# A change to a kernel

A Trainium2 kernel in Tile. Each change is traced through the code before it is run; then its result is given, and at the end why.

## The inputs

From the reference program:

~~~python
D_MODEL = 1024
BATCH = 1
SEQ = 1024
DEPTH = 1
CHUNK = 64
D_SHORT = D_MODEL
D_CONF = D_MODEL
SHORT_K = 3
CONF_K = 31
D_FF = -(-8 * D_MODEL // (3 * 256)) * 256
N_MOD = 6
EPS = 1e-6
LN_EPS = 1e-5
SPLITS = (D_SHORT, 2 * D_SHORT, 3 * D_SHORT,
          3 * D_SHORT + D_CONF, 3 * D_SHORT + 2 * D_CONF,
          3 * D_SHORT + 2 * D_CONF + D_MODEL)
D_IN = 3 * D_SHORT + 2 * D_CONF + 2 * D_MODEL
kernel_name = 'hybrid_shortconv_conformer_gated_block'
_drawn_inputs = setup_inputs
def setup_inputs(seed: int = 0) -> dict:
    key = jax.random.key(seed)
    ks = jax.random.split(key, 20)
    n = jax.random.normal
    d = D_MODEL
    return {
        'x': n(ks[0], (BATCH, SEQ, d), jnp.float32),
        'c': n(ks[1], (BATCH, d), jnp.float32),
        'w_ada': n(ks[2], (DEPTH, d, N_MOD * d), jnp.float32) * (0.5 * d ** -0.5),
        'b_ada': n(ks[3], (DEPTH, N_MOD * d), jnp.float32) * 0.02,
        'norm_mix_g': 1.0 + 0.05 * n(ks[4], (DEPTH, d), jnp.float32),
        'w_in': n(ks[5], (DEPTH, d, D_IN), jnp.float32) * d ** -0.5,
        'conv_short_w': n(ks[6], (DEPTH, SHORT_K, D_SHORT), jnp.float32) * SHORT_K ** -0.5,
        'w_short_out': n(ks[7], (DEPTH, D_SHORT, d), jnp.float32) * D_SHORT ** -0.5,
        'conv_conf_w': n(ks[8], (DEPTH, CONF_K, D_CONF), jnp.float32) * CONF_K ** -0.5,
        'conv_conf_b': n(ks[9], (DEPTH, D_CONF), jnp.float32) * 0.02,
        'conf_ln_g': 1.0 + 0.05 * n(ks[10], (DEPTH, D_CONF), jnp.float32),
        'conf_ln_b': n(ks[11], (DEPTH, D_CONF), jnp.float32) * 0.02,
        'w_conf_out': n(ks[12], (DEPTH, D_CONF, d), jnp.float32) * D_CONF ** -0.5,
        'w_o': n(ks[13], (DEPTH, d, d), jnp.float32) * d ** -0.5,
        'norm_ffn_g': 1.0 + 0.05 * n(ks[14], (DEPTH, d), jnp.float32),
        'w_ffn_in': n(ks[15], (DEPTH, d, 2 * D_FF), jnp.float32) * d ** -0.5,
        'w_ffn_out': n(ks[16], (DEPTH, D_FF, d), jnp.float32) * D_FF ** -0.5,
        'final_norm_g': 1.0 + 0.05 * n(ks[17], (d,), jnp.float32),
    }
def setup_inputs(seed=0):
    import zlib
    import numpy as np
    out = dict(_drawn_inputs(seed))
    spreads = {}
    factors = {'norm_mix_g': 3.012,
     'conv_conf_b': 25.169,
     'conf_ln_g': 46.514,
     'conf_ln_b': 64.0,
     'norm_ffn_g': 4.231}
    for name, (base, spread) in spreads.items():
        noise = np.random.default_rng([zlib.crc32(name.encode()), seed]).standard_normal(out[name].shape)
        drawn = base * np.exp(spread * noise) if base else spread * noise
        out[name] = __import__('jax').numpy.asarray(drawn.astype(out[name].dtype))
    for name, factor in factors.items():
        out[name] = (out[name] * factor).astype(out[name].dtype)
    return out
~~~

## The kernel

This version passes the check below.

~~~python
from contextlib import ExitStack
import numpy as np
import concourse.bass as bass
import concourse.tile as tile
from concourse import mybir
from concourse._compat import with_exitstack
F32 = mybir.dt.float32
F32R = mybir.dt.float32r
AF = mybir.ActivationFunctionType
ALU = mybir.AluOpType
P = 128
D = 1024
T = 1024
H = 512
KC = D // P
DFF = 2816
FC = DFF // P
SK = 3
CK = 31
EPS = 1e-6
LN_EPS = 1e-5
V_GMIX, V_GFFN, V_GFIN, V_LNG, V_LNB, V_CB = (8 * i for i in range(6))
V_SW = 48
V_CW = V_SW + SK * KC
V_ADA = V_CW + CK * KC
NV = V_ADA + 48
ADA_ORDER = [b for k in range(KC) for b in (8 + k, k)] + list(range(16, 48))
LEAD = 7
X1_AT = 2
AHEAD = 2
EARLY = 6
RL_AT = 2
NORM_AT = 2
LAG = 2
POOL_LAST = (0, 3, 5)
PRODUCTS = "1265734"
GROUP, GROUPS = 3, 3
REST = 2 * GROUP * GROUPS
PIECES = [(0, 512), (512, 256), (768, 256)]
FILL = 392
@with_exitstack
def block_kernel(ctx: ExitStack, tc: tile.TileContext, xT, c, vecs, ada, w_first, w_cols,
                 w_short, w_conf, w_o, w_fi, w_fo, w_last, outT):
    nc = tc.nc
    def pool(name, bufs, **kw):
        return ctx.enter_context(tc.tile_pool(name=name, bufs=bufs, **kw))
    def open_pool(name, bufs, stack=None, **kw):
        p = tc.tile_pool(name=name, bufs=bufs, reuse_waits="tile", **kw)
        return p, (stack.enter_context(p) if stack else p.__enter__())
    def close(*pools):
        for p, _ in reversed(pools):
            p.__exit__(None, None, None)
    cp = pool("const", 1)
    fill = pool("fill", 1)
    tp = pool("t", 58)
    rawp = pool("raw", 3)
    whp = pool("wh", 3)
    wlp = pool("wl", 3)
    psp = pool("ps", 8, space=bass.MemoryType.PSUM)
    dram = pool("scratch", 1, space=bass.MemoryType.DRAM)
    phase_0 = [open_pool("pc", 2, side="right")]
    phase_1 = [open_pool(n, b) for n, b in (("gs", 6), ("uc", 9))]
    pcp, gsp, ucp = (p for _, p in phase_0 + phase_1)
    def ps_tile(name):
        return psp.tile([P, H], F32, tag="ps", name=name)
    def hl_tile(name, dt=F32R):
        return tp.tile([P, H], dt, tag="t", name=name)
    def s_tile(name, dt=F32):
        return hl_tile(name, dt)
    def g_tile(name):
        return gsp.tile([P, H], F32, tag="gs", name=name)
    def f32(t):
        return t.bitcast(F32)
    halves = (slice(0, H), slice(H, T))
    nc.gpsimd.memset(fill.tile([P, FILL], F32, name="fill"), 0.0)
    vec = cp.tile([P, NV], F32, name="vec")
    cs = cp.tile([P, D], F32, name="cs")
    ones = cp.tile([P, P], F32, name="ones")
    nc.vector.memset(ones, 1.0)
    eps1 = cp.tile([P, 1], F32, name="eps1")
    nc.vector.memset(eps1, EPS)
    eps2 = cp.tile([P, 1], F32, name="eps2")
    nc.vector.memset(eps2, LN_EPS)
    mod = cp.tile([P, 48], F32, name="mod")
    aff1 = cp.tile([P, KC], F32, name="aff1")
    aff2 = cp.tile([P, KC], F32, name="aff2")
    def col(base, k):
        return vec[:, base + k : base + k + 1]
    def modc(i):
        return mod[:, i : i + 1]
    raws = [rawp]
    def raw_tile(n=1024):
        raws.append(raws.pop(0))
        return raws[-1].tile([P, 1024], F32, tag="raw", name="raw")[:, :n]
    def load(src, n=1024):
        raw = raw_tile(n)
        nc.sync.dma_start(raw, src)
        return raw
    def weights(src, n=1024, after=(), lo_engine=nc.vector):
        return split_w(load(src, n), n, after, lo_engine)
    def split_w(raw, n, after=(), lo_engine=nc.vector):
        wh = whp.tile([P, 1024], F32R, tag="wh", name="wh")[:, :n]
        wl = wlp.tile([P, 1024], F32R, tag="wl", name="wl")[:, :n]
        with ExitStack() as order:
            for ins in after:
                order.enter_context(tc.issue_after(ins))
            nc.scalar.copy(wh, raw)
            lo_engine.tensor_tensor(wl, raw, f32(wh), ALU.subtract)
        return wh, wl
    n_lead = (KC - LEAD // 2) * 2 + 3 * KC + KC - 1
    plan = [(w_first[k], LEAD * P) for k in range(KC)]
    plan += [(w_cols[i], 1024) for i in range(n_lead)]
    plan += [(w_short[k], 1024) for _ in range(2) for k in range(KC)]
    plan += [(w_cols[n_lead + i], 1024) for i in range(KC)]
    plan += [(w[k], 1024) for w in (w_conf, w_o) for _ in range(2) for k in range(KC)]
    ready = []
    def next_w(ahead=AHEAD):
        fetch(ahead + 1)
        return ready.pop(0)
    def fetch(n):
        while plan and len(ready) < n:
            unit = plan.pop(0)
            ready.append(unit() if callable(unit) else weights(*unit))
    def modulation(i, raw=None):
        b = ADA_ORDER[i]
        if raw is None:
            raw = load(ada[i])
        else:
            nc.sync.dma_start(raw, ada[i])
        nc.vector.tensor_tensor_reduce(
            out=raw, in0=raw, in1=cs, scale=1.0, scalar=col(V_ADA, b),
            op0=ALU.mult, op1=ALU.add, accum_out=modc(b),
        )
    def affine(dst, k, sc, g):
        nc.vector.scalar_tensor_tensor(
            out=dst[:, k : k + 1], in0=modc(sc + k), scalar=1.0, in1=col(g, k),
            op0=ALU.add, op1=ALU.mult,
        )
    def mm3(outs, wsl, w, xs, first, last, again=False):
        wh, wl = w[0][:, wsl], w[1][:, wsl]
        for ps, (xh, xl) in zip(outs, xs):
            nc.tensor.matmul(ps, wh, xh, start=first, stop=False, skip_group_check=again)
            nc.tensor.matmul(ps, wh, xl, start=False, stop=False, skip_group_check=again)
        for ps, (xh, _) in zip(outs, xs):
            mm3.ins = nc.tensor.matmul(ps, wl, xh, start=False, stop=last, skip_group_check=again).ins
    def col_block(w, act, hs, name):
        outs = [ps_tile(f"{name}{h}") for h in hs]
        for k in range(KC):
            mm3(outs, slice(k * P, k * P + P), w, [act[k][h] for h in hs], k == 0, k == KC - 1)
        return outs
    def split(src, tile_of, name):
        hi, lo = tile_of(name + "h", dt=F32R), tile_of(name + "l", dt=F32R)
        nc.scalar.copy(hi, src)
        split.ins = nc.vector.tensor_tensor(lo, src, f32(hi), ALU.subtract).ins
        return hi, lo
    def rstd_start(ss, eps, name, n=H, tile_of=g_tile):
        r, t = tile_of(name + "r")[:, :n], tile_of(name + "t")[:, :n]
        ss = ss[:, :n]
        nc.scalar.activation(t, ss, AF.Ln, bias=eps)
        exp = nc.scalar.activation(r, t, AF.Exp, scale=-0.5)
        return ss, eps, r, t, exp.ins
    def rstd_end(ss, eps, r, t, exp):
        nc.vector.scalar_tensor_tensor(out=t, in0=r, scalar=-0.5, in1=r, op0=ALU.mult, op1=ALU.mult)
        nc.vector.scalar_tensor_tensor(out=t, in0=ss, scalar=eps, in1=t, op0=ALU.add, op1=ALU.mult)
        nc.vector.scalar_tensor_tensor(out=r, in0=t, scalar=1.5, in1=r, op0=ALU.add, op1=ALU.mult)
        return r
    def rstd(*args):
        return rstd_end(*rstd_start(*args))
    def load_ln(ins):
        with tc.issue_after(ins):
            nc.scalar.activation(cp.tile([P, 1], F32, name="ln"), ones[:, :1], AF.Ln)
    def modulate(src, r, scale, shift, name):
        begin = nc.vector.scalar_tensor_tensor(out=src, in0=src, scalar=scale, in1=r, op0=ALU.mult, op1=ALU.mult)
        hi, lo = hl_tile(name + "h"), hl_tile(name + "l")
        act = nc.scalar.activation(hi, src, AF.Identity, bias=shift)
        last = nc.vector.scalar_tensor_tensor(
            out=lo, in0=src, scalar=shift, in1=f32(hi), op0=ALU.add, op1=ALU.subtract
        )
        modulate.ins = begin.ins, act.ins, last.ins
        return hi, lo
    def first_operands(act, n=2):
        return [(next_w(), act(k)) for k in range(n)]
    def row_blocks(act, n, name, ops=(), unit=lambda k: next_w()):
        outs = [ps_tile(f"{name}{o}") for o in range(n)]
        ops = list(ops)
        for k in range(KC):
            if k == len(ops):
                xs = act(k)
                ops.append((unit(k), xs))
            if k == KC - 2:
                continue
            for o in range(n):
                for kk in range(KC - 2, KC) if k == KC - 1 else (k,):
                    w, xs = ops[kk]
                    mm3([outs[o]], slice(o * P, o * P + P), w, [xs], kk == 0, kk == KC - 1)
        return outs
    x = {}
    def squares_x(h):
        for k in range(KC):
            x[k, h] = s_tile(f"x{k}{h}")
            nc.sync.dma_start(x[k, h], xT[k, :, halves[h]])
            sq = g_tile("sq")
            nc.scalar.activation(sq, x[k, h], AF.Square, scale=1.0 / 32.0)
            if k == 0:
                acc = sq
            else:
                eng = nc.gpsimd if h else nc.vector
                eng.tensor_tensor(acc, acc, sq, ALU.add)
        return acc
    def norm_start(acc, name, n=H, tile_of=g_tile):
        ss = ps_tile("ss")
        nc.tensor.matmul(ss[:, :n], ones, acc, start=True, stop=True)
        return rstd_start(ss, eps1, name, n, tile_of)
    u = []
    gb_dram = dram.tile([KC, 2, P, H], F32, name="gb_dram")
    def glu(j, h, gl, vc):
        if h == 0:
            t = ucp.tile([P, T + CK - 1], F32, tag="uc", name=f"u{j}")
            nc.gpsimd.memset(t[:, : CK - 1], 0.0)
            u.append(t)
        sig = g_tile("sig")
        nc.scalar.activation(sig, gl, AF.Sigmoid)
        nc.vector.tensor_tensor(u[j][:, CK - 1 + h * H : CK - 1 + (h + 1) * H], vc, sig, ALU.mult)
    def gate_b(j, h, gb):
        sig = g_tile("sig")
        nc.scalar.activation(sig, gb, AF.Sigmoid)
        nc.scalar.dma_start(gb_dram[j, h], sig)
    hT = [[None, None] for _ in range(KC)]
    rx_0 = rstd_end(*norm_start(squares_x(0), "rx0"))
    nc.sync.dma_start(cs, c.to_broadcast([P, D]))
    nc.sync.dma_start(vec, vecs)
    silu = nc.scalar.activation(cs, cs, AF.Silu)
    load_ln(silu.ins)
    def lead_w(k):
        return weights(w_first[k], LEAD * P, modulate.ins[:1], nc.gpsimd if k > X1_AT + 2 else nc.vector)
    def act_x(k, h):
        nonlocal rx_1
        if h == 0:
            with ExitStack() as after:
                if k:
                    after.enter_context(tc.issue_after(modulate.ins[0]))
                for i in range(2 * k, 2 * k + 2):
                    modulation(i, ucp.tile([P, T + CK - 1], F32, tag="uc", name="ada")[:, :D])
            affine(aff1, k, 8, V_GMIX)
        hT[k][h] = modulate(x[k, h], rx_1 if h else rx_0, aff1[:, k : k + 1], modc(k), f"h{k}{h}")
        if h == 0:
            if k == X1_AT:
                rx_1 = squares_x(1)
            elif k == X1_AT + 2:
                with tc.issue_after(mm3.ins), tc.issue_after(modulate.ins[1]):
                    rx_1 = norm_start(rx_1, "rx1")
            elif k == X1_AT + 3:
                with tc.issue_after(modulate.ins[2]):
                    rx_1 = rstd_end(*rx_1)
        return hT[k][h]
    rx_1 = None
    for h in range(2):
        lead = row_blocks(lambda k: act_x(k, h), LEAD, "lead", **({} if h else {"unit": lead_w}))
        for j in range(LEAD // 2):
            glu(j, h, lead[2 * j], lead[2 * j + 1])
        gate_b(0, h, lead[-1])
    def next_cols(name):
        return col_block(next_w(), hT, (0, 1), name)
    for j in range(LEAD // 2, KC):
        gl = next_cols("gl")
        vc = next_cols("vc")
        for h in range(2):
            glu(j, h, gl[h], vc[h])
    q = {}
    for j in range(KC):
        cc = next_cols("cc")
        vs = next_cols("vs")
        p = pcp.tile([P, T + SK - 1], F32, tag="pc", name="p")
        nc.gpsimd.memset(p[:, : SK - 1], 0.0)
        for h in range(2):
            c_sb = g_tile("c_sb")
            nc.scalar.copy(c_sb, cc[h])
            nc.vector.tensor_tensor(p[:, SK - 1 + h * H : SK - 1 + (h + 1) * H], vs[h], c_sb, ALU.mult)
        bs = next_cols("bs")
        for h in range(2):
            cv = s_tile(f"q{j}{h}")
            for s in range(SK):
                src = p[:, h * H + s : h * H + s + H]
                wt = col(V_SW + s * KC, j)
                if s == 0:
                    nc.vector.tensor_scalar(cv, src, wt, None, ALU.mult)
                else:
                    nc.vector.scalar_tensor_tensor(out=cv, in0=src, scalar=wt, in1=cv, op0=ALU.mult, op1=ALU.add)
            nc.vector.tensor_tensor(cv, bs[h], cv, ALU.mult)
            q[j, h] = cv
    for j in range(1, KC):
        gb = next_cols("gb")
        for h in range(2):
            gate_b(j, h, gb[h])
    cv = []
    def conv(j):
        a = ucp.tile([P, T + CK - 1], F32, tag="uc", name=f"cv{j}")[:, :T]
        nc.vector.tensor_scalar(a, u[j][:, :T], col(V_CW, j), col(V_CB, j), ALU.mult, ALU.add)
        for s in range(1, CK):
            nc.vector.scalar_tensor_tensor(
                out=a, in0=u[j][:, s : s + T], scalar=col(V_CW + s * KC, j), in1=a, op0=ALU.mult, op1=ALU.add
            )
        cv.append(a)
    def ln_mean():
        tot = pcp.tile([P, T + SK - 1], F32, tag="pc", name="tot")[:, :T]
        nc.vector.tensor_tensor(tot, cv[0], cv[1], ALU.add)
        for j in range(2, KC):
            nc.vector.tensor_tensor(tot, tot, cv[j], ALU.add)
        nc.vector.tensor_scalar(tot, tot, 1.0 / D, None, ALU.mult)
        mu = pcp.tile([P, T + SK - 1], F32, tag="pc", name="mu")[:, :T]
        for h in range(2):
            mps = ps_tile("mu")
            nc.tensor.matmul(mps, ones, tot[:, halves[h]], start=True, stop=True)
            nc.scalar.copy(mu[:, halves[h]], mps)
        return mu
    def ln_squares():
        sqs = [None, None]
        for j in range(KC):
            nc.vector.tensor_tensor(cv[j], cv[j], mu, ALU.subtract)
            for h in range(2):
                sq = g_tile("sq")
                nc.scalar.activation(sq, cv[j][:, halves[h]], AF.Square, scale=1.0 / 32.0)
                if j == 0:
                    sqs[h] = sq
                else:
                    nc.vector.tensor_tensor(sqs[h], sqs[h], sq, ALU.add)
        return sqs
    def ln_rstd(sqs):
        rl = []
        for h in range(2):
            vps = ps_tile("var")
            nc.tensor.matmul(vps, ones, sqs[h], start=True, stop=True)
            rl.append(rstd(vps, eps2, f"rl{h}"))
        return rl
    for j in range(EARLY):
        conv(j)
    ma = {}
    ops = ()
    begun = []
    def act_a(k, h):
        xs = split(q[k, h], s_tile, "qs")
        begun.append(split.ins)
        return xs
    for h in range(2):
        ya = row_blocks(lambda k: act_a(k, h), KC, "ya", ops)
        if h == 0:
            ops = first_operands(lambda k: act_a(k, 1))
        for o in range(KC):
            ma[o, h] = s_tile(f"ma{o}{h}")
            nc.scalar.copy(ma[o, h], ya[o])
        if h == 0:
            with tc.issue_after(begun[0]):
                for j in range(EARLY, KC):
                    conv(j)
    mu = ln_mean()
    sqs = ln_squares()
    for j in range(KC):
        ga = next_cols("ga")
        for h in range(2):
            sig = g_tile("sig")
            nc.scalar.activation(sig, ga[h], AF.Sigmoid)
            nc.vector.tensor_tensor(ma[j, h], ma[j, h], sig, ALU.mult)
        if j == RL_AT:
            rl = ln_rstd(sqs)
        for i in range(16 + 4 * j, min(20 + 4 * j, 40)):
            modulation(i)
    for k in range(KC):
        affine(aff2, k, 32, V_GFFN)
    close(*phase_0)
    raws[:] = [rawp] * 3 + [open_pool("raw_b", 2, side="right", stack=ctx)[1]] * 2
    def act_b(k, h):
        z = cv[k][:, halves[h]]
        nc.vector.tensor_tensor(z, z, rl[h], ALU.mult)
        nc.scalar.activation(z, z, AF.Silu, bias=col(V_LNB, k), scale=col(V_LNG, k))
        return split(z, s_tile, "zs")
    mg = [[None, None] for _ in range(KC)]
    def join(o, h, g):
        nc.vector.tensor_tensor(g, g, ma[o, h], ALU.add)
        mg[o][h] = split(g, hl_tile, f"mg{o}{h}")
    ops = ()
    for h in range(2):
        yb = row_blocks(lambda k: act_b(k, h), KC, "yb", ops)
        if h == 0:
            ops = first_operands(lambda k: act_b(k, 1))
        gs = []
        for o in range(KC):
            g = g_tile("gb")
            nc.gpsimd.dma_start(g, gb_dram[o, h])
            nc.vector.tensor_tensor(g, yb[o], g, ALU.mult)
            gs.append(g)
            if o >= 4:
                join(o - 4, h, gs[o - 4])
        for o in range(KC - 4, KC):
            join(o, h, gs[o])
    x1 = [None] * KC
    x1_dram = [dram.tile([P, T], F32, name=f"x1_dram{j}") for j in range(KC)]
    def mix(j, h):
        xr = g_tile("xr")
        nc.gpsimd.dma_start(xr, xT[j, :, halves[h]])
        (o,) = col_block(next_w(), mg, (h,), "mix")
        if h == 0:
            x1[j] = ucp.tile([P, T + CK - 1], F32, tag="uc", name=f"x1{j}")[:, :T]
        dst = x1[j][:, halves[h]]
        nc.vector.scalar_tensor_tensor(out=dst, in0=o, scalar=modc(16 + j), in1=xr, op0=ALU.mult, op1=ALU.add)
        nc.gpsimd.dma_start(x1_dram[j][:, halves[h]], dst)
        sq = nc.scalar.activation(xr, dst, AF.Square, scale=1.0 / 32.0)
        if j == KC - 1:
            load_ln(sq.ins)
        if j == 0:
            sums[h] = xr
        else:
            nc.vector.tensor_tensor(sums[h], sums[h], xr, ALU.add)
    def h2_of(k, h, r2, hi_lo=None):
        t = x1[k][:, halves[h]]
        nc.vector.scalar_tensor_tensor(out=t, in0=t, scalar=aff2[:, k : k + 1], in1=r2, op0=ALU.mult, op1=ALU.mult)
        if hi_lo:
            hi, lo = hi_lo
            nc.scalar.activation(hi, t, AF.Identity, bias=modc(24 + k))
            nc.vector.scalar_tensor_tensor(
                out=lo, in0=t, scalar=modc(24 + k), in1=f32(hi), op0=ALU.add, op1=ALU.subtract
            )
        nc.scalar.activation(t, t, AF.Identity, bias=modc(24 + k))
        return t
    def t_pair(name):
        return hl_tile(name + "h"), hl_tile(name + "l")
    def t_split(src, hi, lo, lo_engine=nc.vector):
        nc.scalar.copy(hi, src)
        lo_engine.tensor_tensor(lo, src, f32(hi), ALU.subtract)
    def minus(out, a, b):
        nc.vector.scalar_tensor_tensor(out=out, in0=a, scalar=-1.0, in1=b, op0=ALU.mult, op1=ALU.subtract)
    ts = {m: [None] * (KC // 2) for m in PRODUCTS}
    KH = KC // 2
    def norm_2_first():
        r2 = rstd_end(*norm_start(sums[0], "r2"))
        for k in range(KC):
            ts["12"[k // KH]][k % KH] = hl = t_pair(f"h2{k}")
            h2_of(k, 0, r2, hl)
    def norm_2_last(r2):
        r2 = rstd_end(*r2)
        t2 = []
        for k in range(KH):
            h2_of(k, 1, r2)
            b22 = h2_of(k + KH, 1, r2)
            b11, b12 = (x1[k][:, s] for s in halves)
            nc.vector.tensor_tensor(b11, b11, b12, ALU.subtract)
            t2.append(hl_tile("t2", dt=F32))
            minus(t2[k], b11, b22)
            ts["6"][k] = t_pair("t2")
            t_split(t2[k], *ts["6"][k])
        for k in range(KH):
            ts["5"][k] = t_pair("t1")
            t_split(x1[k][:, halves[0]], *ts["5"][k])
        for k in range(KH):
            b12, b22 = x1[k][:, halves[1]], x1[k + KH][:, halves[1]]
            nc.vector.tensor_tensor(b12, b22, b12, ALU.subtract)
            ts["7"][k] = t_pair("t3")
            t_split(b12, *ts["7"][k])
        for k in range(KH):
            ts["3"][k] = t_pair("b22")
            t_split(x1[k + KH][:, halves[1]], *ts["3"][k], nc.gpsimd)
        for k in range(KH):
            b21 = x1[k + KH][:, halves[0]]
            minus(b21, t2[k], b21)
            ts["4"][k] = t_pair("t4")
            t_split(b21, *ts["4"][k])
    def dual_units(mats, n, early=False):
        a = {}
        def get(*blocks):
            for b in blocks:
                a[b] = load(mats[("11", "12", "21", "22").index(b)], n)
        def unit(m):
            if early:
                get(*{"1": ("11",), "2": ("12",), "6": ("21", "22", "11"), "3": ("12",), "4": ("22",)}.get(m, ()))
            elif m == "1":
                get("11", "12", "21", "22")
            if m in "12":
                return split_w(a["1" + m], n)
            if m == "6":
                a["s1"] = a["22"] if early else raw_tile(n)
                nc.vector.tensor_tensor(a["s1"], a["21"], a["22"], ALU.add)
                nc.vector.tensor_tensor(a["21"], a["21"], a["11"], ALU.add)
                nc.vector.tensor_tensor(a["11"], a["11"], a["s1"], ALU.add)
            elif m == "3":
                nc.vector.tensor_tensor(a["12"], a["12"], a["11"], ALU.add)
            return split_w(a[{"6": "11", "5": "s1", "7": "21", "3": "12", "4": "22"}[m]], n)
        return {m: (lambda m=m: unit(m)) for m in PRODUCTS}
    def product(banks, m, t, evac=None, between=None):
        w = next_w()
        b = {"1": "x", "6": "x", "7": "x", "4": "x", "2": "y", "5": "z", "3": "z"}[m]
        n = len(t)
        for p in range(2):
            if m in "125":
                banks[b, p] = ps_tile(b)
            ps = banks[b, p]
            for k in range(n):
                c0 = (p * n + k) * P
                mm3([ps], slice(c0, c0 + P), w, [t[k]], m in "125" and k == 0, k == n - 1, m in "6734")
            if evac:
                evac(p, m, ps)
            if between and p == 0:
                between()
    sums = {}
    for h in range(2):
        for j in range(KC):
            mix(j, h)
            if h == 1 and j == 0:
                norm_2_first()
    N_IN = FC // 2
    in_units = [dual_units([w_fi[d, m] for m in range(4)], 1024, d < 2) for d in range(N_IN)]
    in_order = [(d, m) for d in range(2) for m in "12"] + [(d, m) for d in range(2) for m in PRODUCTS[2:]]
    in_order += [(d, m) for d in range(2, N_IN) for m in PRODUCTS]
    plan += [in_units[d][m] for d, m in in_order]
    ha = {}
    in_banks = [{} for _ in range(N_IN)]
    def in_evac(d):
        def evac(p, m, ps):
            f = 2 * d + p
            if m in "165":
                ha[f, m] = t = gip.tile([P, H], F32, tag="g", name="g" + m)
                nc.scalar.copy(t, ps)
            elif m == "2":
                nc.vector.tensor_tensor(ha[f, "1"], ps, ha[f, "1"], ALU.add)
            elif m == "7":
                t = ha[f, "5"]
                nc.vector.tensor_tensor(t, ps, t, ALU.add)
                nc.scalar.activation(t, t, AF.Silu, scale=-1.0)
            elif m == "3":
                t = ha[f, "6"]
                nc.vector.tensor_tensor(t, ps, t, ALU.add)
                nc.vector.tensor_tensor(t, t, ha[f, "5"], ALU.mult)
            else:
                t = gip.tile([P, H], F32, tag="g", name="g4")
                nc.scalar.activation(t, ps, AF.Silu, scale=-1.0)
                nc.vector.tensor_tensor(t, t, ha[f, "1"], ALU.mult)
                ha[f, "4"] = t
        return evac
    hid_dram = {}
    def store(key, src):
        s = stagep.tile([P, T], F32R, tag="stage", name="stage")
        t_split(src, s[:, :H], s[:, H:])
        hid_dram[key] = dram.tile([P, T], F32R, name="hid" + "_".join(map(str, key)))
        nc.gpsimd.dma_start(hid_dram[key], s)
    def hid_set(d):
        (b11, b12), (b21, b22) = ((ha[2 * d + p, "4"], ha[2 * d + p, "6"]) for p in range(2))
        if 2 * d >= REST:
            for p, half in enumerate(((b11, b12), (b21, b22))):
                for h in range(2):
                    store((2 * d + p, h), half[h])
            return
        store((d, "1"), b11)
        store((d, "2"), b21)
        t2 = gip.tile([P, H], F32, tag="g", name="t2")
        nc.vector.tensor_tensor(b11, b11, b12, ALU.subtract)
        minus(t2, b11, b22)
        store((d, "6"), t2)
        store((d, "5"), b11)
        nc.vector.tensor_tensor(b12, b22, b12, ALU.subtract)
        store((d, "7"), b12)
        store((d, "3"), b22)
        minus(b21, t2, b21)
        store((d, "4"), b21)
    def t_load(key):
        hl = t_pair("t")
        for t, s in zip(hl, halves):
            nc.gpsimd.dma_start(t, hid_dram[key][:, s])
        return hl
    to = {}
    def group_load(g, m):
        to[g, m] = [t_load((g * GROUP + i, m)) for i in range(GROUP)]
    def in_product(d, m):
        product(in_banks[d], m, ts[m], in_evac(d))
        if d == N_IN - 1:
            group_load(0, m)
    def norm_2_start():
        nonlocal r2
        r2 = norm_start(sums[1], "r2")
    r2 = None
    product(in_banks[0], "1", ts["1"], between=norm_2_start)
    fetch(5)
    norm_2_last(r2)
    close(*phase_1)
    phase_2 = [open_pool("gi", 12)]
    gip = phase_2[0][1]
    raws += [open_pool("raw_a", 2, side="right", stack=ctx)[1]] * 2
    x1ap = open_pool("x1a", 2, side="right", stack=ctx)[1]
    stagep = open_pool("stage", 3, side="right", stack=ctx)[1]
    for p in range(2):
        in_evac(0)(p, "1", in_banks[0]["x", p])
    for d, m in in_order[1:]:
        in_product(d, m)
        if m == PRODUCTS[-1]:
            if 2 <= d < 6:
                modulation(40 + 2 * (d - 2))
                modulation(41 + 2 * (d - 2))
            hid_set(d)
    ng2 = cp.tile([P, KC], F32, name="ng2")
    nc.vector.tensor_scalar(ng2, mod[:, 40:48], -1.0, None, ALU.mult)
    x1 = [x1ap.tile([P, T], F32, tag="x1", name=f"x1{j}") for j in range(2)]
    for j in range(2):
        nc.gpsimd.dma_start(x1[j], x1_dram[j])
    close(*phase_2)
    x1bp = open_pool("x1b", 6, stack=ctx)[1]
    x1 += [x1bp.tile([P, T], F32, tag="x1", name=f"x1{j}") for j in range(2, KC)]
    for j in (4, 5, 2, 3, 6, 7):
        nc.gpsimd.dma_start(x1[j], x1_dram[j])
    def out_evac(d):
        def evac(p, m, ps):
            low = m in "574"
            j = 2 * d + p + 4 * low
            dst = x1[j][:, halves[m in "6537"]]
            nc.vector.scalar_tensor_tensor(
                out=dst, in0=ps, scalar=ng2[:, j : j + 1] if low else modc(40 + j), in1=dst, op0=ALU.mult, op1=ALU.add
            )
        return evac
    hid = {}
    n = 2 * GROUP * P
    for g in range(GROUPS):
        for d in range(2):
            units = dual_units([w_fo[g, d, m] for m in range(4)], n)
            plan += [units[m] for m in PRODUCTS]
    for g in range(GROUPS):
        for d in range(2):
            banks = {}
            for m in PRODUCTS:
                product(banks, m, to[g, m], out_evac(d))
                if d == 0 and m == "1":
                    if g < GROUPS - 1:
                        for q in PRODUCTS:
                            group_load(g + 1, q)
                    else:
                        for h in range(2):
                            for f in range(REST, FC):
                                hid[f, h] = t_load((f, h))
    ws = {}
    for f in range(REST, FC, 2):
        for oh in range(2):
            raw = load(w_last[(f - REST) // 2, oh])
            for d in range(2):
                ws[f + d, oh] = t_pair("lw")
                t_split(raw[:, d * H : (d + 1) * H], *ws[f + d, oh])
    LAST = len(PIECES) - 1
    def wide_tile(name):
        return hl_tile(name, dt=F32)
    def on_pool(i, j):
        return i < LAST or j in POOL_LAST
    def piece_out(i, j):
        at, n = PIECES[i]
        h, off = at // H, at % H
        o = ps_tile("y")[:, :n]
        for f in range(REST, FC):
            xs = tuple(t[:, off : off + n] for t in hid[f, h])
            c0 = (j % 4) * P
            mm3([o], slice(c0, c0 + P), ws[f, j // 4], [xs], f == REST, f == FC - 1)
        dst = x1[j][:, at : at + n]
        evac = nc.vector.scalar_tensor_tensor(out=dst, in0=o, scalar=modc(40 + j), in1=dst, op0=ALU.mult, op1=ALU.add)
        piece_out.ins = evac.ins
        sq = wide_tile("sq")[:, :n]
        act = nc.scalar.activation(sq, dst, AF.Square, scale=1.0 / 32.0)
        if i == LAST and j == KC - 1:
            load_ln(act.ins)
        if on_pool(i, j):
            nc.scalar.activation(dst, dst, AF.Copy, scale=col(V_GFIN, j))
        sqs.append(sq)
    def piece_sum(i, j):
        with tc.issue_after(piece_out.ins):
            nc.vector.tensor_tensor(sqs[0], sqs[0], sqs[j], ALU.add)
    def piece_scale(i, rf):
        at, n = PIECES[i]
        m = H // n
        for j in range(0, KC, m):
            ys = wide_tile("y") if m > 1 else x1[j][:, at : at + n]
            ys = ys.rearrange("p (m n) -> p m n", n=n)
            for d in range(m):
                y, src = ys[:, d], x1[j + d][:, at : at + n]
                if on_pool(i, j + d):
                    nc.gpsimd.tensor_tensor(y, src, rf, ALU.mult)
                else:
                    nc.vector.scalar_tensor_tensor(
                        out=y, in0=src, scalar=col(V_GFIN, j + d), in1=rf, op0=ALU.mult, op1=ALU.mult
                    )
            nc.sync.dma_start(outT[j : j + m, :, at : at + n].rearrange("m p n -> p m n"), ys)
    def piece_norm(i, acc):
        return norm_start(acc, "rf", PIECES[i][1], wide_tile)
    for i in range(len(PIECES)):
        acc, sqs = sqs[0] if i else None, []
        lag = LAG if i == LAST else 0
        for j in range(KC):
            piece_out(i, j)
            if j > lag:
                piece_sum(i, j - lag)
            if i and j == NORM_AT:
                norm = piece_norm(i - 1, acc)
            if i and j == NORM_AT + 3:
                with tc.issue_after(piece_out.ins):
                    rf = rstd_end(*norm)
                piece_scale(i - 1, rf)
        for j in range(KC - lag, KC):
            piece_sum(i, j)
    piece_scale(LAST, rstd_end(*piece_norm(LAST, sqs[0])))
def _chunks(v):
    return v.reshape(-1, P).T
def _cols(w, blocks):
    w = w.reshape(KC, P, -1, P).transpose(2, 1, 0, 3)
    return np.ascontiguousarray(w[blocks]).reshape(len(blocks), P, KC * P)
def _duals(w, rows, ks):
    w = w.reshape(w.shape[0] // P, P, -1, P)
    n = len(rows[0]) // 2
    return np.stack([
        w[list(k)][:, :, list(r)].reshape(len(k), P, n, 2, P).transpose(2, 1, 3, 0, 4).reshape(n, P, -1)
        for r in rows for k in ks
    ], axis=1)
def kernel(**inputs):
    import concourse.bacc as bacc
    from concourse.bass_utils import run_bass_kernel_spmd
    i = {k: np.asarray(v) for k, v in inputs.items()}
    x = i["x"].reshape(T, D)
    vecs = np.concatenate(
        [_chunks(i[n].reshape(-1)) for n in ("norm_mix_g", "norm_ffn_g", "final_norm_g", "conf_ln_g", "conf_ln_b",
                                             "conv_conf_b", "conv_short_w", "conv_conf_w", "b_ada")],
        axis=1,
    )
    w_in = i["w_in"][0]
    j = list(range(KC))
    bs, cc, vs, vc, gl, ga, gb = ([8 * n + m for m in j] for n in range(7))
    n = LEAD // 2
    lead = [b for m in j[:n] for b in (gl[m], vc[m])] + gb[:1]
    order = [b for m in j[n:] for b in (gl[m], vc[m])]
    order += [b for m in j for b in (cc[m], vs[m], bs[m])] + gb[1:] + ga
    w_fi, w_fo = i["w_ffn_in"][0], i["w_ffn_out"][0]
    arrays = {
        "xT": x.T.reshape(KC, P, T),
        "c": i["c"],
        "vecs": vecs,
        "ada": i["w_ada"][0].reshape(D, 48, P).transpose(1, 2, 0)[ADA_ORDER],
        "w_first": w_in.reshape(KC, P, -1, P)[:, :, lead].reshape(KC, P, LEAD * P),
        "w_cols": _cols(w_in, order),
        "w_short": i["w_short_out"][0].reshape(KC, P, D),
        "w_conf": i["w_conf_out"][0].reshape(KC, P, D),
        "w_o": _cols(i["w_o"][0], j),
        "w_fi": _duals(w_fi, [[FC + f for f in range(FC)], list(range(FC))], [range(KC // 2), range(KC // 2, KC)]),
        "w_fo": np.stack([_duals(w_fo, [range(4), range(4, 8)], [range(f, f + 2 * GROUP, 2), range(f + 1, f + 2 * GROUP, 2)])
                          for f in range(0, REST, 2 * GROUP)]),
        "w_last": w_fo[REST * P :].reshape(-1, 2, P, 2, H).transpose(0, 3, 2, 1, 4).reshape(-1, 2, P, 1024),
    }
    nc = bacc.Bacc("TRN2", target_bir_lowering=False, num_devices=1, dynamic_dma_scratch_size=4096)
    feeds, args = {}, []
    for name, a in arrays.items():
        feeds[f"in_{name}"] = np.ascontiguousarray(a)
        args.append(nc.dram_tensor(f"in_{name}", a.shape, F32, kind="ExternalInput").ap())
    args.append(nc.dram_tensor("outT", (KC, P, T), F32, kind="ExternalOutput").ap())
    with tile.TileContext(nc) as tc:
        block_kernel(tc, *args)
    r = run_bass_kernel_spmd(nc, [feeds], core_ids=[0])
    out = r.results[0]["outT"]
    return np.ascontiguousarray(out.reshape(D, T).T).reshape(1, T, D)
~~~

## The check

Each version is built for the chip and then run in the instruction-level simulator with its race detector on. The run must end, and the outputs must be finite and agree with the reference within bounds. A version can fail by a data race, a semaphore race, a deadlock, NaN or inf, wrong values, a read of memory that it has not written, or a refusal by the build. The simulator fills memory that was never written with NaN and refuses most reads of bytes that still belong to an earlier tile. Tile gives a tile its slot at its first write; tiles of one tag take their slots in the order in which the code first writes them, while other ready work may be reordered; a deadlock over slots is found when the kernel is built.

## Change 1, to the kernel above

~~~diff
--- before.py
+++ after.py
@@ -59,8 +59,9 @@
     psp = pool("ps", 8, space=bass.MemoryType.PSUM)
     dram = pool("scratch", 1, space=bass.MemoryType.DRAM)
     phase_0 = [open_pool("pc", 2, side="right")]
-    phase_1 = [open_pool(n, b) for n, b in (("gs", 6), ("uc", 9))]
-    pcp, gsp, ucp = (p for _, p in phase_0 + phase_1)
+    gsp = pool("gs", 6)
+    phase_1 = [open_pool("uc", 9)]
+    pcp, ucp = (p for _, p in phase_0 + phase_1)
     def ps_tile(name):
         return psp.tile([P, H], F32, tag="ps", name=name)
     def hl_tile(name, dt=F32R):
@@ -423,9 +424,9 @@
         return t
     def t_pair(name):
         return hl_tile(name + "h"), hl_tile(name + "l")
-    def t_split(src, hi, lo, lo_engine=nc.vector):
+    def t_split(src, hi, lo):
         nc.scalar.copy(hi, src)
-        lo_engine.tensor_tensor(lo, src, f32(hi), ALU.subtract)
+        nc.vector.tensor_tensor(lo, src, f32(hi), ALU.subtract)
     def minus(out, a, b):
         nc.vector.scalar_tensor_tensor(out=out, in0=a, scalar=-1.0, in1=b, op0=ALU.mult, op1=ALU.subtract)
     ts = {m: [None] * (KC // 2) for m in PRODUCTS}
@@ -457,7 +458,7 @@
             t_split(b12, *ts["7"][k])
         for k in range(KH):
             ts["3"][k] = t_pair("b22")
-            t_split(x1[k + KH][:, halves[1]], *ts["3"][k], nc.gpsimd)
+            t_split(x1[k + KH][:, halves[1]], *ts["3"][k])
         for k in range(KH):
             b21 = x1[k + KH][:, halves[0]]
             minus(b21, t2[k], b21)
@@ -516,7 +517,7 @@
         def evac(p, m, ps):
             f = 2 * d + p
             if m in "165":
-                ha[f, m] = t = gip.tile([P, H], F32, tag="g", name="g" + m)
+                ha[f, m] = t = gip.tile([P, H], F32, tag="g", name="g" + m) if m == "6" else g_tile("g" + m)
                 nc.scalar.copy(t, ps)
             elif m == "2":
                 nc.vector.tensor_tensor(ha[f, "1"], ps, ha[f, "1"], ALU.add)
@@ -575,18 +576,16 @@
         nonlocal r2
         r2 = norm_start(sums[1], "r2")
     r2 = None
-    product(in_banks[0], "1", ts["1"], between=norm_2_start)
-    fetch(5)
+    product(in_banks[0], "1", ts["1"], in_evac(0), norm_2_start)
+    for d, m in in_order[1:4]:
+        in_product(d, m)
     norm_2_last(r2)
     close(*phase_1)
-    phase_2 = [open_pool("gi", 12)]
-    gip = phase_2[0][1]
-    raws += [open_pool("raw_a", 2, side="right", stack=ctx)[1]] * 2
+    raws.append(open_pool("raw_a", 1, side="right", stack=ctx)[1])
     x1ap = open_pool("x1a", 2, side="right", stack=ctx)[1]
-    stagep = open_pool("stage", 3, side="right", stack=ctx)[1]
-    for p in range(2):
-        in_evac(0)(p, "1", in_banks[0]["x", p])
-    for d, m in in_order[1:]:
+    phase_2 = [open_pool("gi", 7), open_pool("stage", 3, side="right")]
+    gip, stagep = (p for _, p in phase_2)
+    for d, m in in_order[4:]:
         in_product(d, m)
         if m == PRODUCTS[-1]:
             if 2 <= d < 6:
~~~

### Trace

**Step 1. The hunks in order.**
1. `gsp = pool("gs", 6)` moves gs out of phase_1 to the life of `ctx`, and phase_1 keeps only `uc`.
2. `t_split` loses `lo_engine`, so its subtraction is always on VectorE.
3. The `b22` splits of norm_2_last move from GpSimd to VectorE.
4. In `in_evac`, products "1" and "5" go to `g_tile` (tag gs), and "6" stays in `gip`.
5. Product (0,"1") evacuates at once, and (0,2), (1,1), (1,2) run before `norm_2_last`. `fetch(5)` is gone. raw_a shrinks from 2 slots to 1, and `raws` gains one entry, not two. gi falls from 12 to 7 slots, and stage joins phase_2.

**Step 2. Space and pool order.** Phase 1 holds the same pools as before. In phase 2, gs 12288 + gi 14336 on the left and raw_b 8192 + raw_a 4096 + x1a 8192 + stage 12288 on the right give 59392 bytes. Before, gi 24576 plus 36864 gave 61440. After phase 2, gs 12288 + x1b 24576 + right 20480 = 57344, also less. Stage is the newest right pool and gi the newest left one when `close(*phase_2)` runs, so each side unwinds last in, first out.

**Step 3. Does the VectorE split have legal operands?** `nc.vector.tensor_tensor(lo, src, f32(hi), ALU.subtract)` reads SBUF and writes an SBUF tile, the form the other splits use. `stagep` and `gip` are globals of the closure, bound before (0,"6"), the first caller that needs `gip`. The early calls evacuate only "1" and "2", which use `g_tile` and `ha[f, "1"]`. `hid_set` first runs after (0,"4"). The names hold.

**Step 4. Can six gs slots deadlock?** First writes run: g1 of f=0, then r and t from `norm_2_start`, then g1 of f=1, 2, 3. That is four g1 tiles plus r and t, six in all. The earlier `sq`/`xr` tiles are released by readers written before. r and t end in `norm_2_last`. (0,"5") takes two slots for g5, which end at (0,"3") with `t, t, ha[f, "5"]`. (0,"4") ends the g1 tiles of f=0, 1. (1,"5") again needs two, which are free. For d=2 the two g1 and two g5 tiles make four. No cycle here.

**Step 5. Seven gi slots.** Each d writes g6, g6, g4, g4, t2, five tiles. The next d's two g6 tiles make seven, and its first g4 waits for a tile of the previous d, whose last readers are in `hid_set(d)`, written earlier. For d=9, 10 there is no t2. This closes too.

**Step 6. PSUM banks.** (0,"1") and (1,"1") leave two x banks each, four live across the first stretch, plus y banks released by evac "2". `norm_2_start` takes one for ss. Eight suffice: 4 x + 2 y + ss = 7, and later y banks wait on evacuations already written.

**Step 7. Raw rotation: the state at the append.** `raw_tile` does `raws.append(raws.pop(0))`, so pools follow a fixed cycle. At the reset the list is R,R,R,B,B (R = raw, B = raw_b). The last `ga` call leaves two units in `ready`, so 32 − 2 = 30 loads of w_conf and w_o follow: a multiple of 5, state unchanged. Then the four early products fetch (0,1), (0,2), (1,1), (1,2) with one tile each, (0,6) with three, and (0,5) with none: seven. Two positions on, the list is R,B,B,R,R, and the append gives R,B,B,R,R,A. Number these 0 to 5.

**Step 8. Raw tiles up to d=2.** (0,3):12 takes 0, (0,4):22 takes 1, (1,6) takes 2, 3, 4, (1,3):12 takes 5, (1,4):22 takes 0. For d=2, `get("11", "12", "21", "22")` takes 1, 2, 3, 4, and `raw_tile(n)` for s1 takes 5. Five tiles, five positions, no trouble.

**Step 9. d=3.** Unit (3,"1") is fetched in product (2,"3") and takes 0, 1, 2, 3: 11 in R, 12 and 21 in B, 22 in R. Unit (3,"2") is fetched in (2,"4"). Then `modulation(40...)` and `modulation(41...)` call `load` and take 4 (R) and 5 (A). Only in product (3,"1") is unit (3,"6") fetched, and s1 takes 0, R. Does R have a slot? It holds 11, 22 and the first modulation tile. That tile ends with its `tensor_tensor_reduce`, so s1 gets its slot. This d gets by.

**Step 10. d=4.** The next position is 1. 11 takes 1 (B), 12 takes 2 (B), 21 takes 3 (R), 22 takes 4 (R). The two modulations after (3,"4") take 5 (A) and 0 (R). s1 then takes 1: B. raw_b has two slots, holding 11 and 12 of this same d. s1's first write is `nc.vector.tensor_tensor(a["s1"], a["21"], a["22"], ALU.add)`.

When does either B tile end? 11 is still read by `a["21"], a["21"], a["11"]`, rewritten by `a["11"], a["11"], a["s1"]`, and read again in unit "3". 12 is read in unit "3" by `a["12"], a["12"], a["11"]`, which needs the 11 already summed with s1. So both releases depend on s1's write, and s1's write needs one of the two releases. No free slot can come from another tile, since B has only these two entries in the cycle.

**Step 11. Did the former count avoid it?** There the cycle had seven entries, and four blocks + two modulations + s1 are exactly seven tiles, so s1 never came round to a pool filled by its own d. With six the seventh tile returns to the position of its own "11".

**Step 12. Does it depend on scheduling?** The order of first writes in a tag follows the code, and both holders are live on any order of ready work. An error in the offset of Step 7 would hardly help: s1 lands on a position one further for each of d=3 to 6, and landing on A would find "11" in its only slot.

**Step 13. Weighing.** The space, gs, gi, PSUM and operand checks close. The raw slots form a cycle at d=4 that no schedule avoids, and slot cycles are found at build, before any value is computed. The forecast is a deadlock over the raw_b slots.

Verdict before the run: it deadlocks (chance of passing: 4 in 100).

### Result

The version deadlocked.

~~~text
DeadlockException: Deadlock detected!
Tile th_9279 (needed by I-9281, InstDMACopy from kernel.py::566) is waiting for a slot of tag 't' of pool 't' (bufs=58); all of that tag's slots are held by b22h_6485, b22h_6489, b22h_6493, b22h_6497, b22l_6486, b22l_6490, b22l_6494, b22l_6498, h20h_5942, h20l_5943, h21h_5948, h21l_5949, h22h_5954, h22l_5955, h23h_5960, h23l_5961, h24h_5966, h24l_5967, h25h_5972, h25l_5973, h26h_5978, h26l_5979, h27h_5984, h27l_5985, t1h_6449, t1h_6453, t1h_6457, t1h_6461, t1l_6450, t1l_6454, t1l_6458, t1l_6462, t2h_6412, t2h_6423, t2h_6434, t2h_6445, t2l_6413, t2l_6424, t2l_6435, t2l_6446, t3h_6466, t3h_6471, [cut]
Tile raw_8009 (needed by I-8010, InstDMACopy from kernel.py::98) is waiting for a slot of tag 'raw' (without tag= or offset=, a tile's tag is its name) of pool 'raw_a' (bufs=1); all of that tag's slots are held by raw_7722.
Tile raw_7547 (needed by I-7548, InstTensorTensor from kernel.py::481) is waiting for a slot of tag 'raw' (without tag= or offset=, a tile's tag is its name) of pool 'raw_b' (bufs=2); all of that tag's slots are held by raw_7427, raw_7429.
Tile raw_7720 (needed by I-7721, InstDMACopy from kernel.py::98) is waiting for a slot of tag 'raw' (without tag= or offset=, a tile's tag is its name) of pool 'raw' (bufs=3); all of that tag's slots are held by raw_7431, raw_7433, raw_7718.
If the tiles on a line above must be live at the same time, raise bufs= for their tag or give some of them another tag.
  line 750, in kernel: with tile.TileContext(nc) as tc:
~~~

## Trying a fix

Step 10 found it: `raw_7547` is d=4's s1, and `raw_7427` and `raw_7429` are its 11 and 12 in `raw_b`. The `raw`, `raw_a` and `th_9279` lines wait behind it. The repair restores Step 11's seventh entry, with `raw_a`'s second slot; `gi` pays 2048 bytes.

~~~diff
--- before.py
+++ after.py
@@ -582,7 +582,7 @@
     norm_2_last(r2)
     close(*phase_1)
-    raws.append(open_pool("raw_a", 1, side="right", stack=ctx)[1])
+    raws += [open_pool("raw_a", 2, side="right", stack=ctx)[1]] * 2
     x1ap = open_pool("x1a", 2, side="right", stack=ctx)[1]
-    phase_2 = [open_pool("gi", 7), open_pool("stage", 3, side="right")]
+    phase_2 = [open_pool("gi", 6), open_pool("stage", 3, side="right")]
     gip, stagep = (p for _, p in phase_2)
     for d, m in in_order[4:]:
~~~

Seven raw tiles precede the append in both versions, so the rotation is the passing kernel's again. Phase 2 holds 24576 bytes left and 36864 right, the former 61440; after it, 61440 again. With six `gi` slots the next second g6 waits for a tile of `hid_set(d)`, which is written earlier and needs at most five. The remaining risk is a fault in the early products or the reuse of stage bytes by x1b, which the deadlock would have hidden. Chance of passing: 90 in 100.

The patched version passed the check.

The run confirms that `raw_a` with two slots and entries, with `gi` at six, passes the check; the patched version was not run on a chip. The patch cures the slot cycle, and the pass bears out that tag `t` brings no deadlock of its own. It gives up the smaller `raw_a` and one `gi` slot of overlap between successive d. Neither of its two edits was run alone, so the run does not prove the need for six.

## Why change 1 failed

In a rotation over pools, a scratch tile must not come round to a pool whose slots are all held by blocks that can end only after the scratch tile is written. The rule comes from `raws.append(raws.pop(0))`, from the order of the additions in `unit`, and from the message.

Before the change, `raws += [...] * 2` gave as many entries as there are tiles from a unit's "11" to its `s1`, the two `modulation` loads included.

On a chip. The build stops while the instructions are being ordered, so no program exists and nothing reaches a chip.

On a chip. The build stops while the instructions are being ordered, so no program exists and nothing reaches a chip.

The trace in hindsight. Step 10 decided it, and the recount of steps 7 to 9 holds: `s1` falls on position 5 at d=2, 0 at d=3 and 1 at d=4. Step 11 rightly found what protected the passing kernel. The patched version agrees: with the seventh entry back, it passes. Its pass also supports steps 4 and 6, since `gs` and the PSUM tiles are as in the change. Step 5 has seven `gi` slots; the patched version has six.

To carry over. When a change removes an entry from a list of pools used in rotation, count every tile drawn from it between a unit's first block and its last scratch tile, other users' loads included, and check where the last one lands.
